# A change to a kernel

A Trainium2 kernel in Tile. Each change is traced through the code before it is run; then its result is given, and at the end why.

## The inputs

From the reference program:

~~~python
D_MODEL = 2048
BATCH = 1
SEQ = 256
DEPTH = 2
DEC_BATCH = 1
DEC_SEQ = 32
PAST_LEN = 256
CHUNK = 64
N_AB_LAYERS = (DEPTH + 1) // 2
N_ATT_LAYERS = DEPTH // 2
RMS_EPS = 1e-6
MIX_WIDTH = D_MODEL
H_RET = 4
DV_RET = MIX_WIDTH // 2 // H_RET
DK_RET = DV_RET
H_GLA = 4
DV_GLA = MIX_WIDTH // 2 // H_GLA
DK_GLA = DV_GLA // 2
GLA_GATE_RANK = 16
GLA_GATE_TAU = 16.0
ROPE_BASE = 10000.0
AB_SPLIT = (H_RET * DK_RET, H_RET * DK_RET, H_RET * DV_RET, H_RET * DV_RET,
            H_GLA * DK_GLA, H_GLA * DK_GLA, H_GLA * DV_GLA, H_GLA * DV_GLA, GLA_GATE_RANK)
AB_IN_WIDTH = 2 * H_RET * DK_RET + 2 * H_RET * DV_RET + 2 * H_GLA * DK_GLA + 2 * H_GLA * DV_GLA + GLA_GATE_RANK
H_ATT = 16
DH_ATT = MIX_WIDTH // H_ATT
LEFT_CHUNKS = 8
MAX_REL = 256
NEG_INF = -1e30
D_FF = 5632
CONV_W = 3
kernel_name = "hybrid_streaming_retention_gla_chunkattn_convffn_step"
~~~

The reference program's inputs, by name, type and shape:

~~~text
x_prompt: float32 [1, 256, 2048]
x_sample: float32 [1, 32, 2048]
state_ret: float32 [1, 1, 4, 256, 256]
state_gla: float32 [1, 1, 4, 128, 256]
cache_attn_k: float32 [1, 1, 256, 16, 128]
cache_attn_v: float32 [1, 1, 256, 16, 128]
state_ffn_conv: float32 [2, 1, 2, 5632]
norm_mix_g: float32 [2, 2048]
w_in_ab: float32 [1, 2048, 7184]
gla_gate_w2: float32 [1, 16, 512]
gla_gate_b: float32 [1, 512]
ret_norm_g: float32 [1, 256]
gla_norm_g: float32 [1, 256]
w_out_ab: float32 [1, 2048, 2048]
w_qkv_att: float32 [1, 2048, 6144]
rel_bias_att: float32 [1, 16, 513]
w_out_att: float32 [1, 2048, 2048]
norm_ffn_g: float32 [2, 2048]
w_ffn_up: float32 [2, 2048, 11264]
ffn_conv_w: float32 [2, 3, 5632]
ffn_conv_b: float32 [2, 5632]
w_ffn_down: float32 [2, 5632, 2048]
norm_final_g: float32 [2048]
~~~

## The kernel

This version passes the check below.

~~~python
import numpy as np
import concourse.bass as bass
from concourse import mybir
F32 = mybir.dt.float32
F32R = mybir.dt.float32r
U32 = mybir.dt.uint32
AF = mybir.ActivationFunctionType
ALU = mybir.AluOpType
PSUM = bass.MemoryType.PSUM
P = 128
D = 2048
KD = D // P
TP = 256
TS = 32
T = TP + TS
FF = 5632
NF = FF // P
HALF = NF // 2
EPS = 1e-6
H_RET = 4
H_GLA = 4
H_ATT = 16
RANK = 16
WCH = 8
LEVELS = (128, 64, 32, 16, 8, 4, 2)
RELW = 2 * 256 + 1 + TS
NEG = -1e30
QA, KA, VA, GA, QB, KB, VB, GB = 0, 8, 16, 24, 32, 36, 40, 48
class Trunk:
    def __init__(self, tc, a, ctx):
        self.tc, self.nc, self.a = tc, tc.nc, a
        pool = lambda name, bufs, **kw: ctx.enter_context(tc.tile_pool(name=name, bufs=bufs, **kw))
        self.cp = pool("const", 1)
        self.wp = pool("wts", 4)
        self.sp = pool("small", 2)
        self.acc_ps = pool("acc", 4, space=PSUM)
        self.mm_ps = pool("mm", 4, space=PSUM)
    def const(self, name, shape, dt=F32, src=None, eng=None):
        t = self.cp.tile(shape, dt, name=name, tag=name)
        if src is not None:
            (eng or self.nc.gpsimd).dma_start(t, src)
        return t
    def weights(self, src, n, lo=False):
        nc = self.nc
        w = self.wp.tile([P, WCH, P], F32, name="w", tag="w", bufs=4)[:, :n, :]
        h = self.wp.tile([P, WCH, P], F32R, name="wh", tag="wh", bufs=3)[:, :n, :]
        l = self.wp.tile([P, WCH, P], F32R, name="wl", tag="wl", bufs=3)[:, :n, :]
        nc.sync.dma_start(w, src)
        nc.scalar.copy(h, w)
        nc.vector.tensor_tensor(l, w, h.bitcast(F32), op=ALU.subtract)
        return h, l
    def project(self, src, xh, xl, nk, k0=0, chunks=None, part=None, ps=None):
        if ps is None:
            ps = self.acc_ps.tile([P, 512], F32, name="acc", tag="acc")[:, :T]
        chunks = chunks or range(0, nk, WCH)
        for c in chunks if part is None else chunks[part : part + 1]:
            n = min(WCH, nk - c)
            h, l = self.weights(src[:, k0 + c : k0 + c + n, :], n)
            for j in range(n):
                first, last = c == chunks[0] and j == 0, c == chunks[-1] and j == n - 1
                self.passes(ps, h[:, j, :], l[:, j, :], xh[c + j], xl[c + j], first, last)
        return ps
    def input_product(self, w):
        return self.project(w, self.xh, self.xl, KD)
    def passes(self, ps, h, l, xh, xl, first, last):
        nc = self.nc
        nc.tensor.matmul(ps, lhsT=h, rhs=xh, start=first, stop=False)
        nc.tensor.matmul(ps, lhsT=h, rhs=xl, start=False, stop=False)
        nc.tensor.matmul(ps, lhsT=l, rhs=xh, start=False, stop=last)
    def first_project(self, src, x):
        nc = self.nc
        ps = self.acc_ps.tile([P, 512], F32, name="acc", tag="acc")[:, :T]
        for c in range(0, KD, WCH):
            cuts = (0, 2, 8) if c == 0 else (8, 12, 16)
            for i, j in zip(cuts, cuts[1:]):
                nc.sync.dma_start(x[:, i:j, :], self.a["xT"][:, i:j, :])
                if j == cuts[1]:
                    h, l = self.weights(src[:, c : c + WCH, :], WCH)
            for j in range(WCH):
                k = c + j
                self.gain_in(k, 0)
                self.passes(ps, h[:, j, :], l[:, j, :], self.xh[k], self.xl[k], k == 0, k == KD - 1)
        return ps
    def first_squares(self, x):
        nc, sq = self.nc, x
        for c in range(0, KD, 4):
            nc.scalar.activation(sq[:, c : c + 4, :], x[:, c : c + 4, :], AF.Square)
            if c:
                nc.vector.tensor_tensor(sq[:, 0:4, :], sq[:, 0:4, :], sq[:, c : c + 4, :], op=ALU.add)
        nc.vector.tensor_tensor(sq[:, 0:2, :], sq[:, 0:2, :], sq[:, 2:4, :], op=ALU.add)
        nc.vector.tensor_tensor(sq[:, 0, :], sq[:, 0, :], sq[:, 1, :], op=ALU.add)
        self.ssq = sq[:, 0, :]
    def mm(self):
        return self.mm_ps.tile([P, 512], F32, name="mm", tag="mm")
    def split(self, h, l, v):
        self.nc.scalar.copy(h, v)
        self.nc.vector.tensor_tensor(l, v, h.bitcast(F32), op=ALU.subtract)
    def rsqrt(self, out, ms_ps, inv_n, p=P, n=T, tag="rs"):
        nc = self.nc
        v = self.sp.tile([p, n], F32, name="rv", tag=tag + "v", bufs=1)
        s = self.sp.tile([p, n], F32, name="rsq", tag=tag + "s", bufs=1)
        y = self.sp.tile([p, n], F32, name="ry", tag=tag + "y", bufs=1)
        nc.vector.tensor_scalar(v, ms_ps, inv_n, EPS, op0=ALU.mult, op1=ALU.add)
        nc.scalar.activation(s, v, AF.Sqrt)
        nc.vector.reciprocal(y, s)
        nc.vector.tensor_tensor(s, y, y, op=ALU.mult)
        nc.vector.scalar_tensor_tensor(s, s, -0.5, v, op0=ALU.mult, op1=ALU.mult)
        nc.vector.scalar_tensor_tensor(out, s, 1.5, y, op0=ALU.add, op1=ALU.mult)
    def norm_in(self, k, n):
        self.gain_in(k, n)
        self.square_in(k)
    def gain_in(self, k, n):
        nc = self.nc
        g = self.gains[:, n, k : k + 1]
        nc.scalar.activation(self.xh[k], self.x[k], AF.Copy, scale=g)
        nc.vector.scalar_tensor_tensor(
            self.xl[k], self.x[k], g, self.xh[k].bitcast(F32), op0=ALU.mult, op1=ALU.subtract
        )
    def square_in(self, k, apart=False):
        nc = self.nc
        if apart:
            self.sq_last = self.sp.tile([P, T], F32, name="sql", tag="sq", bufs=2)
            nc.scalar.activation(self.sq_last, self.x[k], AF.Square)
        elif k == 0:
            self.ssq = self.sp.tile([P, T], F32, name="ssq", tag="ssq", bufs=2)
            nc.scalar.activation(self.ssq, self.x[k], AF.Square)
        else:
            sq = self.sp.tile([P, T], F32, name="sq", tag="sq", bufs=2)
            nc.scalar.activation(sq, self.x[k], AF.Square)
            nc.vector.tensor_tensor(self.ssq, self.ssq, sq, op=ALU.add)
    def norm_stat(self):
        nc = self.nc
        m = T // 3
        ps = self.mm()
        parts = [self.ssq] + ([self.sq_last] if self.sq_last is not None else [])
        for t in range(3):
            for i, x in enumerate(parts):
                nc.tensor.matmul(
                    ps[:m, t : t + 1], lhsT=x[:, t * m : (t + 1) * m], rhs=self.ones[:, :1],
                    start=i == 0, stop=i == len(parts) - 1,
                )
        r = self.sp.tile([m, 3], F32, name="rn", tag="rn", bufs=1)
        self.rsqrt(r, ps[:m, :3], 1.0 / D, m, 3, "rn")
        d = self.sp.tile([m, 3, m], F32, name="rd", tag="rd", bufs=1)
        for t in range(3):
            nc.vector.tensor_scalar(d[:, t, :], self.ident[:m, :m], r[:, t : t + 1], None, op0=ALU.mult)
        ps = self.mm()[:, :T]
        for t in range(3):
            nc.tensor.matmul(
                ps[:, t * m : (t + 1) * m], lhsT=self.ones[:m, :], rhs=d[:, t, :], start=True, stop=True
            )
        nc.scalar.copy(self.R, ps)
    def run(self, ctx):
        nc, a = self.nc, self.a
        self.xh = [self.const(f"xh{k}", [P, T], F32R) for k in range(KD)]
        self.xl = [self.const(f"xl{k}", [P, T], F32R) for k in range(KD)]
        self.R = self.const("R", [P, T])
        self.ones = self.const("ones", [P, P])
        nc.vector.memset(self.ones, 1.0)
        self.gains = self.const("gains", [P, 5, KD], F32, a["gains"], nc.scalar)
        self.sq_last = None
        with self.tc.tile_pool(name="in", bufs=1) as pool:
            sums = self.start(pool)
        bp = ctx.enter_context(self.tc.tile_pool(name="b", bufs=1))
        self.bh = [bp.tile([P, T], F32R, name=f"bh{k}", tag=f"bh{k}") for k in range(KD)]
        self.bl = [bp.tile([P, T], F32R, name=f"bl{k}", tag=f"bl{k}") for k in range(KD)]
        with self.tc.tile_pool(name="ab", bufs=1) as pool:
            self.ab_mixer(pool, *sums)
        with self.tc.tile_pool(name="x", bufs=1) as xp:
            x = xp.tile([P, KD, T], F32, name="x", tag="x")
            self.x = [x[:, k, :] for k in range(KD)]
            for k in range(0, KD, 4):
                nc.sync.dma_start(x[:, k : k + 4, :], a["xT"][:, k : k + 4, :])
            self.out_proj(a["w_out_ab"], 1, (WCH, 0))
            with self.tc.tile_pool(name="f0", bufs=2) as pool:
                self.ffn(pool, 0, 2)
            with self.tc.tile_pool(name="c", bufs=2) as pool:
                self.chain(
                    [self.att_head(pool, hd) for hd in range(H_ATT)],
                    lambda: self.out_start(a["w_out_att"], (0, WCH)),
                )
            self.out_proj(a["w_out_att"], 3, (0, WCH))
            with self.tc.tile_pool(name="f1", bufs=2) as pool:
                self.ffn(pool, 1, 4)
    def chain(self, heads, tail):
        next(heads[0])
        for i, h in enumerate(heads):
            next(h)
            if i + 1 < len(heads):
                next(heads[i + 1])
            else:
                tail()
            next(h, None)
    def out_start(self, w, chunks):
        self.started = [self.project(w[m], self.bh, self.bl, KD, chunks=chunks, part=0) for m in range(2)]
    def start(self, pool):
        nc, a = self.nc, self.a
        w = a["w_in"]
        x_in = self._one(pool, "x_in", [P, KD, T])
        wlo = self._one(pool, "wlo", [P, KD, RANK], a["w_lo"])
        self.x = [x_in[:, k, :] for k in range(KD)]
        k0 = self.first_project(w[KB], x_in)
        lo_ps = self.acc_ps.tile([P, 512], F32, name="acc", tag="acc")[:, :T]
        for c in range(0, KD, WCH):
            h = self.wp.tile([P, WCH, P], F32R, name="wh", tag="wh", bufs=3)
            nc.gpsimd.memset(h.bitcast(F32)[:, :, 2 * RANK :], 0.0)
            src = wlo[:, c : c + WCH, :]
            nc.scalar.copy(h[:, :, :RANK], src)
            nc.vector.tensor_tensor(
                h[:, :, RANK : 2 * RANK], src, h[:, :, :RANK].bitcast(F32), op=ALU.subtract
            )
            for j in range(WCH):
                k = c + j
                nc.tensor.matmul(lo_ps, lhsT=h[:, j, :], rhs=self.xh[k], start=k == 0, stop=False)
                nc.tensor.matmul(lo_ps, lhsT=h[:, j, :], rhs=self.xl[k], start=False, stop=k == KD - 1)
        q0 = self.input_product(w[QB])
        self.first_squares(x_in)
        self.ident = self.const("ident", [P, P], F32, a["ident"])
        self.norm_stat()
        return k0, q0, lo_ps
    def out_proj(self, w, n, chunks):
        for m in range(KD):
            if m < len(self.started):
                ps = self.project(w[m], self.bh, self.bl, KD, chunks=chunks, part=1, ps=self.started[m])
            else:
                ps = self.project(w[m], self.bh, self.bl, KD, chunks=chunks)
            self.nc.vector.tensor_tensor(self.x[m], self.x[m], ps, op=ALU.add)
            self.norm_in(m, n)
        self.norm_stat()
    def ffn(self, pool, layer, n):
        nc, a = self.nc, self.a
        convp = self._one(pool, "convp", [P, NF, 4], a["convp"][:, layer])
        hist = self._one(pool, "hist", [P, NF, 2], a["hist"][:, layer])
        conv_out = self._one(pool, "conv_out", [P, NF, 4])
        gps = [self._one(pool, f"gp{i}", [P, T + 4]) for i in range(3)]
        for gp in gps:
            nc.gpsimd.memset(gp[:, 0:2], 0.0)
        bh = self.bh + [self._one(pool, f"bh{k}", [P, T], None, F32R) for k in range(KD, HALF)]
        bl = self.bl + [self._one(pool, f"bl{k}", [P, T], None, F32R) for k in range(KD, HALF)]
        up, down = a["w_ffn_up"][layer], a["w_ffn_down"][layer]
        last = layer == 1
        for half in range(2):
            for fl in range(HALF):
                f = half * HALF + fl
                g = self.input_product(up[f])
                u = self.input_product(up[NF + f])
                gp = gps[f % 3]
                nc.gpsimd.tensor_copy(gp[:, TP + 2 : TP + 4], hist[:, f, :])
                nc.vector.tensor_tensor(gp[:, 2 : TP + 2], g[:, :TP], self.R[:, :TP], op=ALU.mult)
                nc.vector.tensor_tensor(gp[:, TP + 4 :], g[:, TP:], self.R[:, TP:], op=ALU.mult)
                nc.gpsimd.tensor_copy(conv_out[:, f, 0:2], gp[:, TP : TP + 2])
                nc.gpsimd.tensor_copy(conv_out[:, f, 2:4], gp[:, T + 2 : T + 4])
                cw = convp[:, f, :]
                W = T + 2
                gc = pool.tile([P, W], F32, name="gc", tag="gc")
                nc.vector.tensor_scalar(gc, gp[:, 0:W], cw[:, 0:1], cw[:, 3:4], op0=ALU.mult, op1=ALU.add)
                for w in (1, 2):
                    nc.vector.scalar_tensor_tensor(
                        gc, gp[:, w : w + W], cw[:, w : w + 1], gc, op0=ALU.mult, op1=ALU.add
                    )
                s = pool.tile([P, W], F32, name="sg", tag="sg")
                nc.scalar.activation(s, gc, AF.Silu)
                v = pool.tile([P, T], F32, name="v", tag="v")
                nc.vector.tensor_tensor(v, u, self.R, op=ALU.mult)
                nc.vector.tensor_tensor(v[:, :TP], v[:, :TP], s[:, :TP], op=ALU.mult)
                nc.vector.tensor_tensor(v[:, TP:], v[:, TP:], s[:, TP + 2 :], op=ALU.mult)
                self.split(bh[fl], bl[fl], v)
            if last and half == 1:
                nc.scalar.activation(self.R[:, :1], self.R[:, :1], AF.Sqrt)
            if half == 1:
                nc.gpsimd.dma_start(a["conv_out"][:, layer], conv_out)
            for m in range(KD):
                ps = self.project(down[m], bh, bl, HALF, half * HALF)
                nc.vector.tensor_tensor(self.x[m], self.x[m], ps, op=ALU.add)
                if half == 1:
                    if last:
                        self.square_in(m, m == KD - 1)
                        if m < KD - 1:
                            nc.scalar.activation(self.x[m], self.x[m], AF.Copy, scale=self.gains[:, n, m : m + 1])
                    else:
                        self.norm_in(m, n)
        self.norm_stat()
        if last:
            y = pool.tile([P, KD, T], F32, name="y", tag="y", bufs=1)
            cuts = (0, 2, 6, 11, 16)
            for i, j in zip(cuts, cuts[1:]):
                for k in range(i, j):
                    if k == KD - 1:
                        nc.vector.scalar_tensor_tensor(
                            y[:, k, :], self.x[k], self.gains[:, n, k : k + 1], self.R, op0=ALU.mult, op1=ALU.mult
                        )
                        continue
                    eng = nc.gpsimd if k % 3 == 1 else nc.vector
                    eng.tensor_tensor(y[:, k, :], self.x[k], self.R, op=ALU.mult)
                nc.sync.dma_start(a["yT"][:, i:j, :], y[:, i:j, :])
    def gate(self, pool, w, i):
        z = pool.tile([P, T], F32, name=f"gz{i}", tag=f"gz{i}", bufs=1)
        self.nc.vector.tensor_tensor(z, self.input_product(w), self.R, op=ALU.mult)
        return z
    def head_out(self, pool, o, gates, hd, g):
        nc = self.nc
        sq = pool.tile([P, T], F32, name="hsq", tag="hsq", bufs=1)
        sq2 = pool.tile([P, T], F32, name="hsq2", tag="hsq2", bufs=1)
        nc.scalar.activation(sq, o[0], AF.Square)
        nc.scalar.activation(sq2, o[1], AF.Square)
        nc.vector.tensor_tensor(sq, sq, sq2, op=ALU.add)
        ps = self.mm()[:, :T]
        nc.tensor.matmul(ps, lhsT=self.ones, rhs=sq, start=True, stop=True)
        rstd = pool.tile([P, T], F32, name="hr", tag="hr", bufs=2)
        self.rsqrt(rstd, ps, 1.0 / 256)
        for i in range(2):
            z = gates[i]
            nc.scalar.activation(z, z, AF.Silu)
            on = pool.tile([P, T], F32, name="on", tag="on", bufs=2)
            nc.vector.scalar_tensor_tensor(on, o[i], g[:, i : i + 1], rstd, op0=ALU.mult, op1=ALU.mult)
            nc.vector.tensor_tensor(on, on, z, op=ALU.mult)
            self.split(self.bh[2 * hd + i], self.bl[2 * hd + i], on)
    def to_tokens(self, pool, feats, name, width, scale=None, bufs=1):
        nc = self.nc
        out = pool.tile([P, 3, width], F32, name=name, tag=name, bufs=bufs)
        for t in range(3):
            n = P if t < 2 else TS
            ps = self.mm()
            for i, f in enumerate(feats):
                nc.tensor.transpose(ps[:n, i * P : (i + 1) * P], f[:, t * P : t * P + n], self.ident)
            if scale is None:
                nc.scalar.copy(out[:n, t, :], ps[:n, :width])
            else:
                nc.vector.tensor_scalar(out[:n, t, :], ps[:n, :width], scale[:n, t : t + 1], None, op0=ALU.mult)
        return out
    def scaled(self, pool, ps, name, scale=None, rev=False):
        nc = self.nc
        z = pool.tile([P, T], F32, name=name, tag=name)
        if scale is None:
            nc.vector.tensor_tensor(z[:, ::-1] if rev else z, ps, self.R, op=ALU.mult)
        else:
            nc.vector.scalar_tensor_tensor(z, ps, scale, self.R, op0=ALU.mult, op1=ALU.mult)
        return z
    def ab_mixer(self, pool, k0, q0, lo_ps):
        nc, a = self.nc, self.a
        w = a["w_in"]
        one = lambda name, shape, src=None, dt=F32: self._one(pool, name, shape, src, dt)
        la = [one("lah", [P, 3, 512], None, F32R), one("lal", [P, 3, 512], None, F32R)]
        lvl = one("lvl", [P, 9, P], None, F32R)
        for i, n in ((0, 8), (8, 1)):
            f = self.wp.tile([P, WCH, P], F32, name="w", tag="w", bufs=4)[:, :n, :]
            nc.sync.dma_start(f, a["lvl"][:, i : i + n, :])
            nc.scalar.copy(lvl[:, i : i + n, :], f)
        masks = one("masks", [P, 7, 64], a["masks"], U32)
        eyem = self.ident.bitcast(U32)
        w2 = one("w2", [2 * RANK + 1, 512], a["w2"])
        lo = one("lo", [2 * RANK + 1, T])
        nc.vector.memset(lo, 1.0)
        nc.vector.tensor_tensor(lo[: 2 * RANK], lo_ps[: 2 * RANK], self.R[: 2 * RANK], op=ALU.mult)
        hg = one("hg", [P, 2, 2], a["hg"])
        def gates():
            e = pool.tile([P, 9, T], F32, name="E", tag="E").rearrange("p l t -> p (l t)")
            z = []
            for t in range(3):
                n = P if t < 2 else TS
                z.append((self.mm()[:n], e[:n, t * 512 : (t + 1) * 512], n))
                ps, x, _ = z[t]
                nc.tensor.matmul(ps, lhsT=lo[:, t * P : t * P + n], rhs=w2, start=True, stop=True)
                nc.scalar.activation(x, ps, AF.Abs)
            for _, x, _ in z:
                nc.scalar.activation(x, x, AF.Exp, scale=-1.0)
            for _, x, _ in z:
                nc.scalar.activation(x, x, AF.Ln, bias=1.0)
            for t, (ps, x, n) in enumerate(z):
                nc.vector.scalar_tensor_tensor(x, ps, 0.0, x, op0=ALU.min, op1=ALU.subtract)
                self.split(la[0][:n, t, :], la[1][:n, t, :], x)
        late = {}
        def ret(hd):
            if hd == 0:
                late["cos"], late["sin"] = one("cosR", [P, T], a["cos"]), one("sinR", [P, T], a["sin"])
                for t in late.values():
                    nc.vector.tensor_tensor(t, t, self.R, op=ALU.mult)
                late["kdec"] = one("kdec", [P, H_RET, 3], a["kdec"])
                late["qdec"] = one("qdec", [P, H_RET, TS], a["qdec"])
            yield from self.ret_head(pool, hd, w, late["cos"], late["sin"], late["kdec"], late["qdec"], hg)
        heads = [
            self.gla_head(pool, hd, w, la, lvl, masks, eyem, hg, (k0, q0, gates) if hd == 0 else None)
            for hd in range(H_GLA)
        ] + [ret(hd) for hd in range(H_RET)]
        self.chain(heads, lambda: self.out_start(a["w_out_ab"], (WCH, 0)))
    def _one(self, pool, name, shape, src=None, dt=F32):
        t = pool.tile(shape, dt, name=name, tag=name, bufs=1)
        if src is not None:
            self.nc.gpsimd.dma_start(t, src)
        return t
    def gla_head(self, pool, hd, w, la, lvl, masks, eyem, hg, first):
        nc, a = self.nc, self.a
        k = first[0] if first else self.input_product(w[KB + hd])
        k = self.scaled(pool, k, "k0")
        q = first[1] if first else self.input_product(w[QB + hd])
        q = self.scaled(pool, q, "q0", P**-0.5)
        yield
        v = [self.scaled(pool, self.input_product(w[VB + 2 * hd]), "v0")]
        if first:
            first[2]()
        v.append(self.scaled(pool, self.input_product(w[VB + 2 * hd + 1]), "v1"))
        z = [self.gate(pool, w[GB + 2 * hd], 0)] if first else []
        vt = self.to_tokens(pool, v, "vt", 256, bufs=2)
        st = pool.tile([P, 256], F32, name="st", tag="st")
        nc.gpsimd.dma_start(st, a["state_gla"][hd])
        E = pool.tile([P, 9, T], F32, name="E", tag="E", bufs=1)
        d = slice(hd * P, (hd + 1) * P)
        def decay(ps, t, n, m):
            for i in range(2):
                nc.tensor.matmul(ps, lhsT=la[i][:n, t, d], rhs=m, start=i == 0, stop=i == 1)
        for t in range(2):
            c = slice(t * P, (t + 1) * P)
            ps = self.mm()
            decay(ps, t, P, lvl[:, 0:4, :])
            nc.scalar.activation(E[:, 0:4, c], ps.rearrange("p (l t) -> p l t", l=4), AF.Exp)
            ps = self.mm()
            if t == 0:
                decay(ps[:, :384], t, P, lvl[:, 4:7, :])
                decay(ps[:, 384:], t, P, lvl[:, 8, :])
            else:
                decay(ps, t, P, lvl[:, 4:8, :])
            nc.scalar.activation(E[:, 4:8, c], ps.rearrange("p (l t) -> p l t", l=4), AF.Exp)
        ps = self.mm()
        decay(ps[:, :P], 1, P, lvl[:, 8, :])
        decay(ps[:, P : P + 7 * TS], 2, TS, lvl[:TS, 2:9, :TS])
        nc.scalar.activation(E[:, 8, P:TP], ps[:, :P], AF.Exp)
        nc.scalar.activation(
            E[:, 2:9, TP:], ps[:, P : P + 7 * TS].rearrange("p (l t) -> p l t", l=7), AF.Exp
        )
        z.append(self.gate(pool, w[GB + 2 * hd + len(z)], len(z)))
        pT = [pool.tile([P, T - t * P], F32, name=f"pT{t}", tag=f"pT{t}") for t in range(2)]
        pS = pool.tile([TS, TS], F32, name="pS", tag="pS")
        nc.gpsimd.memset(pT[0][:, :P], 0.0)
        nc.gpsimd.memset(pT[1][:, :P], 0.0)
        nc.gpsimd.memset(pS, 0.0)
        sc = [self.mm(), self.mm(), self.mm()]
        halves = lambda x, l: x.rearrange("p (b two h) -> p b two h", two=2, h=l // 2)
        for i, l in enumerate(LEVELS):
            n = T if l <= TS else TP
            qk = pool.tile([P, T], F32, name="qk", tag="qk", bufs=3)
            for s, src in ((0, k), (1, q)):
                nc.vector.tensor_tensor(
                    halves(qk[:, :n], l)[:, :, s, :],
                    halves(src[:, :n], l)[:, :, s, :],
                    halves(E[:, i, :n], l)[:, :, s, :],
                    op=ALU.mult,
                )
            for t in range(2 if l > TS else 3):
                m = P if t < 2 else TS
                x = qk[:, t * P : t * P + m]
                rhs = halves(x, l)[:, :, 1, :]
                o = sc[t][:m, i * 64 : i * 64 + m // 2]
                nc.tensor.matmul(o, lhsT=x, rhs=rhs, start=True, stop=True)
        for t in range(3):
            m = P if t < 2 else TS
            dst = pT[t][:, :P] if t < 2 else pS
            for i, l in enumerate(LEVELS):
                if l > m:
                    continue
                hv = halves(dst, l)[:, :, 1, :]
                shape = dict(h=l // 2)
                nc.vector.copy_predicated(
                    hv,
                    masks[:m, i, : m // 2].rearrange("p (b h) -> p b h", **shape),
                    sc[t][:m, i * 64 : i * 64 + m // 2].rearrange("p (b h) -> p b h", **shape),
                )
        qk = pool.tile([P, T], F32, name="qk", tag="qk", bufs=3)
        nc.vector.tensor_tensor(qk[:, :P], k[:, :P], E[:, 7, :P], op=ALU.mult)
        nc.vector.tensor_tensor(qk[:, P:], q[:, P:], E[:, 7, P:], op=ALU.mult)
        ps = self.mm()
        nc.tensor.matmul(ps[:, :P], lhsT=qk[:, :P], rhs=qk[:, P:TP], start=True, stop=True)
        for t in range(3):
            m = P if t < 2 else TS
            c = slice(t * P, t * P + m)
            dst = pT[t][:, :P] if t < 2 else pS
            nc.tensor.matmul(ps[:m, P + t * P : P + t * P + m], lhsT=k[:, c], rhs=q[:, c], start=True, stop=True)
        nc.scalar.copy(pT[0][:, P:TP], ps[:, :P])
        for t in range(3):
            m = P if t < 2 else TS
            dst = pT[t][:, :P] if t < 2 else pS
            nc.vector.copy_predicated(dst, eyem[:m, :m], ps[:m, P + t * P : P + t * P + m])
        if not first:
            z.append(self.gate(pool, w[GB + 2 * hd + 1], 1))
        o = []
        for i in range(2):
            c = slice(i * P, (i + 1) * P)
            po = self.mm()[:, :T]
            nc.tensor.matmul(po[:, :TP], lhsT=vt[:, 0, c], rhs=pT[0][:, :TP], start=True, stop=False)
            nc.tensor.matmul(po[:, P:TP], lhsT=vt[:, 1, c], rhs=pT[1][:, :P], start=False, stop=True)
            nc.tensor.matmul(po[:, TP:], lhsT=vt[:TS, 2, c], rhs=pS, start=True, stop=False)
            nc.tensor.matmul(po[:, TP:], lhsT=st[:, c], rhs=qk[:, TP:], start=False, stop=True)
            ob = pool.tile([P, T], F32, name=f"o{i}", tag=f"o{i}", bufs=2)
            nc.scalar.copy(ob, po)
            o.append(ob)
        kf = pool.tile([P, T], F32, name="kf", tag="kf", bufs=1)
        nc.vector.tensor_scalar(kf[:, :P], qk[:, :P], E[:, 7, TP - 1 : TP], None, op0=ALU.mult)
        nc.vector.tensor_tensor(kf[:, P:], k[:, P:], E[:, 8, P:], op=ALU.mult)
        kft = self.to_tokens(pool, [kf], "kt", P)
        ps = self.mm()
        for t in range(2):
            nc.tensor.matmul(ps[:, :256], lhsT=kft[:, t, :], rhs=vt[:, t, :], start=t == 0, stop=t == 1)
        nc.tensor.matmul(ps[:, 256:], lhsT=kft[:TS, 2, :], rhs=vt[:TS, 2, :], start=True, stop=True)
        so = pool.tile([P, 2, 256], F32, name="so", tag="so", bufs=1)
        nc.scalar.copy(so[:, 0, :], ps[:, :256])
        nc.vector.scalar_tensor_tensor(
            so[:, 1, :], st, E[:, 7, T - 1 : T], ps[:, 256:], op0=ALU.mult, op1=ALU.add
        )
        nc.gpsimd.dma_start(a["gla_out"][hd], so)
        yield
        self.head_out(pool, o, z, 4 + hd, hg[:, 1, :])
    def ret_head(self, pool, hd, w, cosR, sinR, kdec, qdec, hg):
        nc, a = self.nc, self.a
        dec = pool.tile([P, 416], F32, name="dec", tag="dec")
        nc.gpsimd.dma_start(dec, a["dec"][hd])
        st = pool.tile([P, 2, 256], F32, name="st", tag="st")
        nc.gpsimd.dma_start(st, a["state_ret"][hd])
        def rope(base, name):
            z = [self.input_product(w[base + 2 * hd + i]) for i in range(2)]
            out = [pool.tile([P, T], F32, name=f"{name}{i}", tag=f"{name}{i}") for i in range(2)]
            for i, op in ((0, ALU.subtract), (1, ALU.add)):
                tmp = pool.tile([P, T], F32, name="rt", tag="rt", bufs=2)
                nc.vector.tensor_tensor(out[i], z[i], cosR, op=ALU.mult)
                nc.vector.tensor_tensor(tmp, z[1 - i], sinR, op=ALU.mult)
                nc.vector.tensor_tensor(out[i], out[i], tmp, op=op)
            return out
        k = rope(KA, "k")
        q = rope(QA, "q")
        yield
        v = [
            self.scaled(pool, self.input_product(w[VA + 2 * hd + i]), f"v{i}")
            for i in range(2)
        ]
        kt = self.to_tokens(pool, k, "kt", 256, kdec[:, hd, :])
        ps = self.mm()
        for i in range(2):
            nc.tensor.matmul(ps[:, :TP], lhsT=k[i][:, :P], rhs=q[i][:, :TP], start=i == 0, stop=i == 1)
        for i in range(2):
            nc.tensor.matmul(ps[:, TP : TP + P], lhsT=k[i][:, P:TP], rhs=q[i][:, P:TP], start=i == 0, stop=i == 1)
        for i in range(2):
            nc.tensor.matmul(ps[:TS, 384:416], lhsT=k[i][:, TP:], rhs=q[i][:, TP:], start=i == 0, stop=i == 1)
        pT = pool.tile([P, 416], F32, name="pT0", tag="pT0")
        nc.vector.tensor_tensor(pT[:, :384], ps[:, :384], dec[:, :384], op=ALU.mult)
        nc.vector.tensor_tensor(pT[:TS, 384:], ps[:TS, 384:416], dec[:TS, 384:], op=ALU.mult)
        qs = pool.tile([P, 2, TS], F32, name="qs", tag="qs")
        for i in range(2):
            nc.vector.tensor_tensor(qs[:, i, :], q[i][:, TP:], qdec[:, hd, :], op=ALU.mult)
        z = [self.gate(pool, w[GA + 2 * hd], 0)]
        vt = self.to_tokens(pool, v, "vt", 256, bufs=2)
        z.append(self.gate(pool, w[GA + 2 * hd + 1], 1))
        o = []
        for i in range(2):
            c = slice(i * P, (i + 1) * P)
            po = self.mm()[:, :T]
            nc.tensor.matmul(po[:, :TP], lhsT=vt[:, 0, c], rhs=pT[:, :TP], start=True, stop=False)
            nc.tensor.matmul(po[:, P:TP], lhsT=vt[:, 1, c], rhs=pT[:, TP : TP + P], start=False, stop=True)
            nc.tensor.matmul(po[:, TP:], lhsT=vt[:TS, 2, c], rhs=pT[:TS, 384:], start=True, stop=False)
            for j in range(2):
                nc.tensor.matmul(po[:, TP:], lhsT=st[:, j, c], rhs=qs[:, j, :], start=False, stop=j == 1)
            ob = pool.tile([P, T], F32, name=f"o{i}", tag=f"o{i}", bufs=2)
            nc.scalar.copy(ob, po)
            o.append(ob)
        so = pool.tile([P, 2, 2, 256], F32, name="so", tag="so", bufs=1)
        g32 = float(np.float32(np.exp(TS * np.log1p(-(2.0 ** (-5.0 - hd))))))
        for i in range(2):
            c = slice(i * P, (i + 1) * P)
            ps = self.mm()
            for t in range(2):
                nc.tensor.matmul(ps[:, :256], lhsT=kt[:, t, c], rhs=vt[:, t, :], start=t == 0, stop=t == 1)
            nc.tensor.matmul(ps[:, 256:], lhsT=kt[:TS, 2, c], rhs=vt[:TS, 2, :], start=True, stop=True)
            nc.scalar.copy(so[:, 0, i, :], ps[:, :256])
            nc.vector.scalar_tensor_tensor(
                so[:, 1, i, :], st[:, i, :], g32, ps[:, 256:], op0=ALU.mult, op1=ALU.add
            )
        nc.gpsimd.dma_start(a["ret_out"][hd], so)
        yield
        self.head_out(pool, o, z, hd, hg[:, 0, :])
    def att_head(self, pool, hd):
        nc, a = self.nc, self.a
        w = a["w_qkv"]
        scale = P**-0.5
        X = mybir.AxisListType.X
        kc = pool.tile([P, TP], F32, name="kc", tag="kc")
        vc = pool.tile([P, 2, P], F32, name="vc", tag="vc")
        nc.gpsimd.dma_start(kc, a["cache_k"][hd])
        nc.gpsimd.dma_start(vc, a["cache_v"][hd])
        bias = pool.tile([P, TP], F32, name="bias", tag="bias")
        bias_s = pool.tile([TS, T], F32, name="bias_s", tag="bias_s")
        rel = a["rel"]
        toep = lambda n, m, c: bass.AP(rel.tensor, rel.offset + hd * RELW + c, [[1, n], [1, m]])
        nc.gpsimd.dma_start(bias, toep(P, TP, 256 - 127))
        nc.gpsimd.dma_start(bias_s, toep(TS, T, 256 - 31))
        nc.gpsimd.memset(bias[:64, :64], NEG)
        q = self.scaled(pool, self.input_product(w[hd]), "aq", scale)
        k = self.scaled(pool, self.input_product(w[16 + hd]), "ak", rev=True)
        nc.gpsimd.dma_start(a["k_out"][hd], k)
        yield
        v = self.scaled(pool, self.input_product(w[32 + hd]), "av", rev=True)
        nc.gpsimd.dma_start(a["v_out"][hd], v)
        vt = pool.tile([P, 3, P], F32, name="avt", tag="avt")
        ps = self.mm()
        nc.tensor.transpose(ps[:, :P], v[:, TS : TS + P], self.ident)
        nc.tensor.transpose(ps[:, P:TP], v[:, TS + P :], self.ident)
        nc.tensor.transpose(ps[:TS, TP : TP + P], v[:, :TS], self.ident)
        nc.scalar.copy(vt[:, 0:2, :], ps[:, :TP].rearrange("p (t d) -> p t d", t=2))
        nc.scalar.copy(vt[:TS, 2, :], ps[:TS, TP : TP + P])
        ps = self.mm()
        nc.tensor.matmul(ps[:, :P], lhsT=q[:, :P], rhs=k[:, TS + P :], start=True, stop=True)
        nc.tensor.matmul(ps[:, P:384], lhsT=q[:, P:TP], rhs=k[:, TS:], start=True, stop=True)
        pss = self.mm()[:TS]
        nc.tensor.matmul(pss[:, :TS], lhsT=q[:, TP:], rhs=k[:, :TS], start=True, stop=True)
        nc.tensor.matmul(pss[:, TS:T], lhsT=q[:, TP:], rhs=kc, start=True, stop=True)
        s = pool.tile([P, 384], F32, name="as", tag="as")
        ss = pool.tile([TS, T], F32, name="ass", tag="ass")
        mx = pool.tile([P, 3], F32, name="mx", tag="mx")
        sm = pool.tile([P, 3], F32, name="sm", tag="sm")
        nc.vector.memset(mx, 0.0)
        nc.vector.memset(sm, 1.0)
        nc.vector.tensor_tensor(s[:, :P], ps[:, :P], bias[:, :P], op=ALU.add)
        nc.vector.tensor_tensor(s[:, P:], ps[:, P:384], bias, op=ALU.add)
        nc.vector.tensor_tensor(ss, pss[:, :T], bias_s, op=ALU.add)
        parts = ((s[:, :P], P, 0), (s[:, P:], P, 1), (ss, TS, 2))
        for x, n, i in parts:
            nc.vector.tensor_reduce(mx[:n, i : i + 1], x, axis=X, op=ALU.max, negate=True)
        for x, n, i in parts:
            nc.scalar.activation(x, x, AF.Exp, bias=mx[:n, i : i + 1], accum_out=sm[:n, i : i + 1])
        nc.vector.reciprocal(sm, sm)
        for x, n, i in parts:
            nc.vector.tensor_scalar(x, x, sm[:n, i : i + 1], None, op0=ALU.mult)
        yield
        p0 = pool.tile([P, T], F32, name="ap0", tag="ap0")
        p1 = pool.tile([P, P + TS], F32, name="ap1", tag="ap1")
        p2 = pool.tile([TS, TS], F32, name="ap2", tag="ap2")
        ps = self.mm()
        small = self.ident[:TS, :TS]
        nc.tensor.transpose(ps[:, :P], s[:, :P], self.ident)
        nc.tensor.transpose(ps[:, P:TP], s[:, TP:384], self.ident)
        nc.tensor.transpose(ps[:, TP:T], ss[:, TS + P :], small)
        nc.scalar.copy(p0, ps[:, :T])
        ps = self.mm()
        nc.tensor.transpose(ps[:, :P], s[:, P:TP], self.ident)
        nc.tensor.transpose(ps[:, P : P + TS], ss[:, TS : TS + P], small)
        nc.tensor.transpose(ps[:TS, P + TS : P + 2 * TS], ss[:, :TS], small)
        nc.scalar.copy(p1, ps[:, : P + TS])
        nc.scalar.copy(p2, ps[:TS, P + TS : P + 2 * TS])
        po = self.mm()[:, :T]
        nc.tensor.matmul(po[:, :TP], lhsT=vt[:, 1, :], rhs=p0[:, :TP], start=True, stop=False)
        nc.tensor.matmul(po[:, P:TP], lhsT=vt[:, 0, :], rhs=p1[:, :P], start=False, stop=True)
        nc.tensor.matmul(po[:, TP:], lhsT=vc[:, 1, :], rhs=p0[:, TP:], start=True, stop=False)
        nc.tensor.matmul(po[:, TP:], lhsT=vc[:, 0, :], rhs=p1[:, P:], start=False, stop=False)
        nc.tensor.matmul(po[:, TP:], lhsT=vt[:TS, 2, :], rhs=p2, start=False, stop=True)
        self.split(self.bh[hd], self.bl[hd], po)
def _tiles(w):
    k, m = w.shape
    return np.ascontiguousarray(w.reshape(k // P, P, m // P, P).transpose(2, 1, 0, 3))
def _cols(v):
    v = v.reshape(*v.shape[:-1], v.shape[-1] // P, P)
    return np.moveaxis(v, -1, 0)
def _constants():
    f32 = np.float32
    half = 128
    inv = (10000.0 ** (-(np.arange(half, dtype=f32) / f32(half)).astype(np.float64))).astype(f32)
    pos = np.arange(T, dtype=f32)
    ang = (inv[:, None] * pos[None, :]).astype(f32).astype(np.float64)
    c = {"cos": np.cos(ang).astype(f32), "sin": np.sin(ang).astype(f32)}
    c["ident"] = np.eye(P, dtype=f32)
    s, t = np.arange(P)[:, None], np.arange(P)[None, :]
    lvl = np.zeros((P, 9, P), f32)
    masks = np.zeros((P, 7, 64), np.uint32)
    for i, l in enumerate(LEVELS):
        mid = t // l * l + l // 2
        behind = t >= mid
        lvl[:, i] = np.where(behind, (s >= mid) & (s <= t), (s > t) & (s < mid))
        m = (s // l == t // l) & (s < mid) & behind
        masks[:, i] = m[:, behind[0]]
    lvl[:, 7] = s <= t
    lvl[:, 8] = s > t
    c["lvl"], c["masks"] = lvl / f32(16.0), masks
    lg = np.log1p(-(2.0 ** (-5.0 - np.arange(H_RET))))
    dec = np.zeros((H_RET, P, 416))
    kdec = np.zeros((P, H_RET, 3))
    qdec = np.zeros((P, H_RET, TS))
    j = np.arange(P)[:, None]
    for h in range(H_RET):
        for lo, i, j0 in ((0, np.arange(TP), 0), (TP, np.arange(P, TP), P), (384, np.arange(TS), 0)):
            diff = i[None, :] - (j0 + j)
            dec[h, :, lo : lo + len(i)] = np.where(diff >= 0, np.exp(np.maximum(diff, 0) * lg[h]), 0.0) / 16
        kdec[:, h, 0] = np.exp((TP - 1 - np.arange(P)) * lg[h]) / 16
        kdec[:, h, 1] = np.exp((P - 1 - np.arange(P)) * lg[h]) / 16
        kdec[:, h, 2] = np.exp(np.maximum(TS - 1 - np.arange(P), 0) * lg[h]) / 16
        qdec[:, h, :] = np.exp((np.arange(TS) + 1.0) * lg[h])
    c["dec"], c["kdec"], c["qdec"] = dec.astype(f32), kdec.astype(f32), qdec.astype(f32)
    return c
_OUTS = {
    "yT": (P, KD, T),
    "ret_out": (H_RET, P, 2, 2, 256),
    "gla_out": (H_GLA, P, 2, 256),
    "k_out": (H_ATT, P, T),
    "v_out": (H_ATT, P, T),
    "conv_out": (P, 2, NF, 4),
}
def kernel(**inputs):
    from contextlib import ExitStack
    import concourse.bacc as bacc
    import concourse.tile as tile
    from concourse.bass_utils import run_bass_kernel_spmd
    x = {k: np.asarray(v) for k, v in inputs.items()}
    arr = dict(_constants())
    xt = np.concatenate([x["x_prompt"][0], x["x_sample"][0]], axis=0)
    arr["xT"] = xt.T.reshape(KD, P, T).transpose(1, 0, 2)
    g = np.stack(
        [x["norm_mix_g"][0], x["norm_ffn_g"][0], x["norm_mix_g"][1], x["norm_ffn_g"][1], x["norm_final_g"]]
    )
    arr["gains"] = _cols(g)
    arr["w_in"] = _tiles(x["w_in_ab"][0][:, : 56 * P])
    arr["w_lo"] = x["w_in_ab"][0][:, 56 * P :].reshape(KD, P, RANK).transpose(1, 0, 2)
    arr["w_out_ab"] = _tiles(x["w_out_ab"][0])
    arr["w_qkv"] = _tiles(x["w_qkv_att"][0])
    arr["w_out_att"] = _tiles(x["w_out_att"][0])
    arr["w_ffn_up"] = np.stack([_tiles(w) for w in x["w_ffn_up"]])
    arr["w_ffn_down"] = np.stack([_tiles(w) for w in x["w_ffn_down"]])
    arr["w2"] = np.concatenate([x["gla_gate_w2"][0], x["gla_gate_w2"][0], x["gla_gate_b"]], axis=0)
    arr["hg"] = _cols(np.concatenate([x["ret_norm_g"], x["gla_norm_g"]], axis=0))
    cp = np.concatenate([x["ffn_conv_w"], x["ffn_conv_b"][:, None]], axis=1)
    arr["convp"] = _cols(cp).transpose(0, 1, 3, 2)
    arr["hist"] = _cols(x["state_ffn_conv"][:, 0]).transpose(0, 1, 3, 2)
    arr["state_ret"] = x["state_ret"][0, 0].reshape(H_RET, 2, P, 256).transpose(0, 2, 1, 3)
    arr["state_gla"] = x["state_gla"][0, 0]
    arr["cache_k"] = x["cache_attn_k"][0, 0, ::-1].transpose(1, 2, 0)
    arr["cache_v"] = x["cache_attn_v"][0, 0, ::-1].reshape(2, P, H_ATT, P).transpose(2, 1, 0, 3)
    rel = x["rel_bias_att"][0]
    arr["rel"] = np.concatenate([rel, np.repeat(rel[:, -1:], TS, axis=1)], axis=1)
    arr = {k: np.ascontiguousarray(v) for k, v in arr.items()}
    nc = bacc.Bacc("TRN2", target_bir_lowering=False, num_devices=1)
    aps = {
        k: nc.dram_tensor(f"in_{k}", v.shape, mybir.dt.from_np(v.dtype), kind="ExternalInput").ap()
        for k, v in arr.items()
    }
    for k, s in _OUTS.items():
        aps[k] = nc.dram_tensor(f"out_{k}", s, F32, kind="ExternalOutput").ap()
    with tile.TileContext(nc) as tc, ExitStack() as ctx:
        Trunk(tc, aps, ctx).run(ctx)
    r = run_bass_kernel_spmd(nc, [{f"in_{k}": v for k, v in arr.items()}], core_ids=[0])
    o = {k: np.asarray(r.results[0][f"out_{k}"]) for k in _OUTS}
    y = o["yT"].transpose(2, 1, 0).reshape(T, D)
    ret = o["ret_out"].transpose(2, 0, 3, 1, 4).reshape(2, 1, 1, H_RET, 256, 256)
    gla = o["gla_out"].transpose(2, 0, 1, 3).reshape(2, 1, 1, H_GLA, P, 256)
    kk = o["k_out"][:, :, ::-1].transpose(2, 0, 1)[None, None]
    vv = o["v_out"][:, :, ::-1].transpose(2, 0, 1)[None, None]
    cv = o["conv_out"].reshape(P, 2, NF, 2, 2).transpose(3, 1, 4, 2, 0).reshape(2, 2, 1, 2, FF)
    out = (
        y[None, :TP], y[None, TP:], ret[0], gla[0], kk[:, :, :TP], vv[:, :, :TP], cv[0],
        ret[1], gla[1], kk[:, :, TP:], vv[:, :, TP:], cv[1],
    )
    return tuple(np.ascontiguousarray(z) for z in out)
~~~

## The check

Each version is built for the chip and then run in the instruction-level simulator with its race detector on. The run must end, and the outputs must be finite and agree with the reference within bounds. A version can fail by a data race, a semaphore race, a deadlock, NaN or inf, wrong values, a read of memory that it has not written, or a refusal by the build. The simulator fills memory that was never written with NaN and refuses most reads of bytes that still belong to an earlier tile. Tile gives a tile its slot at its first write; tiles of one tag take their slots in the order in which the code first writes them, while other ready work may be reordered; a deadlock over slots is found when the kernel is built. The race detector takes semaphore waits and drains, with what follows from them, as order. Queue order serves between TensorE's matmuls and transposes, except in the row-tile case below; on another engine it does not order a compute instruction's write after an earlier compute instruction's read, whatever the distance. It also counts as data races, when nothing orders them, two engines on one PSUM bank and 32-partition quadrant, reads included; two matmuls from different row tiles of one tiling mode into one bank and quadrant; and two Pool instructions in which different Q7 cores both read or both write the same 16 partitions, the cores being counted from each operand's start partition. A wait on an engine's compute instruction covers its earlier compute instructions. Most reads of SBUF or PSUM bytes last written under another tensor's name are refused, padding included.

## Change 1, to the kernel above

~~~diff
--- before.py
+++ after.py
@@ -176,21 +176,22 @@
                 self.ffn(pool, 0, 2)
             with self.tc.tile_pool(name="c", bufs=2) as pool:
                 self.chain(
-                    [self.att_head(pool, hd) for hd in range(H_ATT)],
+                    [self.att_head(pool, hd) for hd in range(H_ATT)], 3,
                     lambda: self.out_start(a["w_out_att"], (0, WCH)),
                 )
             self.out_proj(a["w_out_att"], 3, (0, WCH))
             with self.tc.tile_pool(name="f1", bufs=2) as pool:
                 self.ffn(pool, 1, 4)
-    def chain(self, heads, tail):
-        next(heads[0])
-        for i, h in enumerate(heads):
-            next(h)
-            if i + 1 < len(heads):
-                next(heads[i + 1])
-            else:
-                tail()
-            next(h, None)
+    def chain(self, heads, front, tail):
+        for _ in range(front):
+            next(heads[0])
+        for h, n in zip(heads, heads[1:] + [None]):
+            for i in range(front):
+                if n is not None:
+                    next(n)
+                elif i == 0:
+                    tail()
+                next(h, None)
     def out_start(self, w, chunks):
         self.started = [self.project(w[m], self.bh, self.bl, KD, chunks=chunks, part=0) for m in range(2)]
     def start(self, pool):
@@ -382,7 +383,7 @@
             self.gla_head(pool, hd, w, la, lvl, masks, eyem, hg, (k0, q0, gates) if hd == 0 else None)
             for hd in range(H_GLA)
         ] + [ret(hd) for hd in range(H_RET)]
-        self.chain(heads, lambda: self.out_start(a["w_out_ab"], (WCH, 0)))
+        self.chain(heads, 2, lambda: self.out_start(a["w_out_ab"], (WCH, 0)))
     def _one(self, pool, name, shape, src=None, dt=F32):
         t = pool.tile(shape, dt, name=name, tag=name, bufs=1)
         if src is not None:
@@ -400,7 +401,6 @@
             first[2]()
         v.append(self.scaled(pool, self.input_product(w[VB + 2 * hd + 1]), "v1"))
         z = [self.gate(pool, w[GB + 2 * hd], 0)] if first else []
-        vt = self.to_tokens(pool, v, "vt", 256, bufs=2)
         st = pool.tile([P, 256], F32, name="st", tag="st")
         nc.gpsimd.dma_start(st, a["state_gla"][hd])
         E = pool.tile([P, 9, T], F32, name="E", tag="E", bufs=1)
@@ -428,6 +428,7 @@
             E[:, 2:9, TP:], ps[:, P : P + 7 * TS].rearrange("p (l t) -> p l t", l=7), AF.Exp
         )
         z.append(self.gate(pool, w[GB + 2 * hd + len(z)], len(z)))
+        vt = self.to_tokens(pool, v, "vt", 256, bufs=2)
         pT = [pool.tile([P, T - t * P], F32, name=f"pT{t}", tag=f"pT{t}") for t in range(2)]
         pS = pool.tile([TS, TS], F32, name="pS", tag="pS")
         nc.gpsimd.memset(pT[0][:, :P], 0.0)
@@ -596,19 +597,20 @@
         yield
         v = self.scaled(pool, self.input_product(w[32 + hd]), "av", rev=True)
         nc.gpsimd.dma_start(a["v_out"][hd], v)
-        vt = pool.tile([P, 3, P], F32, name="avt", tag="avt")
-        ps = self.mm()
-        nc.tensor.transpose(ps[:, :P], v[:, TS : TS + P], self.ident)
-        nc.tensor.transpose(ps[:, P:TP], v[:, TS + P :], self.ident)
-        nc.tensor.transpose(ps[:TS, TP : TP + P], v[:, :TS], self.ident)
-        nc.scalar.copy(vt[:, 0:2, :], ps[:, :TP].rearrange("p (t d) -> p t d", t=2))
-        nc.scalar.copy(vt[:TS, 2, :], ps[:TS, TP : TP + P])
+        yield
         ps = self.mm()
         nc.tensor.matmul(ps[:, :P], lhsT=q[:, :P], rhs=k[:, TS + P :], start=True, stop=True)
         nc.tensor.matmul(ps[:, P:384], lhsT=q[:, P:TP], rhs=k[:, TS:], start=True, stop=True)
         pss = self.mm()[:TS]
         nc.tensor.matmul(pss[:, :TS], lhsT=q[:, TP:], rhs=k[:, :TS], start=True, stop=True)
         nc.tensor.matmul(pss[:, TS:T], lhsT=q[:, TP:], rhs=kc, start=True, stop=True)
+        vt = pool.tile([P, 3, P], F32, name="avt", tag="avt")
+        pv = self.mm()
+        nc.tensor.transpose(pv[:, :P], v[:, TS : TS + P], self.ident)
+        nc.tensor.transpose(pv[:, P:TP], v[:, TS + P :], self.ident)
+        nc.tensor.transpose(pv[:TS, TP : TP + P], v[:, :TS], self.ident)
+        nc.scalar.copy(vt[:, 0:2, :], pv[:, :TP].rearrange("p (t d) -> p t d", t=2))
+        nc.scalar.copy(vt[:TS, 2, :], pv[:TS, TP : TP + P])
         s = pool.tile([P, 384], F32, name="as", tag="as")
         ss = pool.tile([TS, T], F32, name="ass", tag="ass")
         mx = pool.tile([P, 3], F32, name="mx", tag="mx")
@@ -642,6 +644,7 @@
         nc.tensor.transpose(ps[:TS, P + TS : P + 2 * TS], ss[:, :TS], small)
         nc.scalar.copy(p1, ps[:, : P + TS])
         nc.scalar.copy(p2, ps[:TS, P + TS : P + 2 * TS])
+        yield
         po = self.mm()[:, :T]
         nc.tensor.matmul(po[:, :TP], lhsT=vt[:, 1, :], rhs=p0[:, :TP], start=True, stop=False)
         nc.tensor.matmul(po[:, P:TP], lhsT=vt[:, 0, :], rhs=p1[:, :P], start=False, stop=True)
~~~

### Trace

**Step 1. Hunks.**
- H1: the attention `chain` call gains `front=3`.
- H2: `chain` is rewritten: `front` calls of `next(heads[0])`, then per pair `front` rounds of `next(n)` followed by `next(h, None)`; `tail()` at `i == 0` of the last head.
- H3: the `ab_mixer` call gains `front=2`; pool "ab" has `bufs=1`.
- H4/H5: in `gla_head`, `vt = self.to_tokens(...)` moves below the `E` activations and the gate; tags "vt" (2), "v0"/"v1" (1), "mm" (4).
- H6: in `att_head`, a `yield` follows `v`; the `avt` transposes move after the score matmuls into `pv`, a third "mm" tile.
- H7: a `yield` before `po`. Pool "c" has `bufs=2`.

**Step 2. `ab` order, front=2.** Each head has two yields: segment A (k, q), B (body), C (`head_out`).
- Prologue: A0, B0.
- Pair (0,1): i=0: A1, C0; i=1: B1, then `next(h0, None)` returns None.
- Pair (3,4): A4 (`ret(0)`), C3, B4.
- Last (7, None): i=0: `tail()`, C7; i=1: nothing.

The old order was A0, B0, A1, C0, B1, A2, C1, …, B7, tail, C7. The sequences are identical. Each head gets exactly two plain `next` calls, against two yields, so no StopIteration escapes. H3 leaves the trace unchanged.

**Step 3. Moved `vt` in `gla_head`.** Is `vt` read before it is written? Its first read is `lhsT=vt[:, 0, c]` in the `po` loop, below the new position.

Does any "mm" tile span the move? The three `gates()` tiles have their last reader at `scalar_tensor_tensor(x, ps, 0.0, x, ...)` inside `gates()`. The five decay tiles are each read by their Exp activation directly. `to_tokens` takes three "mm" tiles, each freed by its `nc.scalar.copy`, before `sc = [self.mm(), self.mm(), self.mm()]` is written. In trace order the peak stays at `sc`'s 3, within the four slots.

`v0`/`v1` are still read within B(h); B(h+1) rewrites them later. The gate `gz0`, now written before `vt`, waits for its previous reader in C(h-1), which is traced earlier and does not depend on `vt`. No cycle forms.

**Step 4. Attention order, front=3.** Four yields give five segments: A (kc, vc, bias, q, k), B (v), C (scores, vt, softmax), D (p0/p1/p2), E (po, split).
- Prologue: A0, B0, C0.
- Pair (0,1): A1, D0; B1, E0; C1, None.
- Pair (7,8): A8, D7; B8, E7; C8.
- Last (15, None): `tail()`, D15; E15; None.

Every head runs all five segments: three through `next(n)` (head 0 through `next(heads[0])`), two through `next(h, None)`. E falls off the generator's end, and the default absorbs it. All sixteen `self.split(self.bh[hd], self.bl[hd], po)` are traced.

**Step 5. SBUF slots, two per tag.** The sequence around head h is A(h+1), D(h), B(h+1), E(h), C(h+1), A(h+2).
- `kc`, `bias`, `bias_s`, `aq`, `ak`: written in A(h), last read in C(h). A(h+2) comes after C(h+1), so at most two are live.
- `vc`: written in A(h), last read in E(h) by `lhsT=vc[:, 0, :]`. Is a third `vc` needed before E(h)? A(h+1) takes the second slot; A(h+2) is traced after E(h). Two suffice.
- `av`: written in B(h), read by the `v_out` DMA and the transposes in C(h), both before B(h+1).
- `avt`: written in C(h), read in E(h), which precedes C(h+1).
- `as`/`ass`: C(h) to D(h). `ap0..2`: D(h) to E(h), with only B(h+1) between.

No tag needs a slot whose release lies later in the trace. No tag or shape is new, so SBUF use does not grow.

**Step 6. "mm" slots.** Segment C writes `ps`, `pss`, `pv`: three of four. Does `pv` wait on a tile freed only later? At C(h+1) the previous tiles are D(h)'s two (freed by the p0/p1/p2 copies) and E(h)'s `po` (freed by `split`), all traced earlier. `ps` and `pss` are freed by the bias adds, which need the bias DMAs and the `bias` memset from A. No "mm" tile lives across a yield: both new yields sit just before a `self.mm()`. Total banks remain 4 + 4 = 8.

**Step 7. The rename to `pv`.** Do the later reads of `ps` still see scores? The lines `tensor_tensor(s[:, :P], ps[:, :P], ...)` and `ps[:, P:384]` use the name `ps`, which the moved block no longer rebinds. All `pv` reads are covered by writes: columns 0:128 and 128:256 on 128 partitions, 256:384 on `:TS` partitions, matching `pv[:, :TP]` and `pv[:TS, TP : TP + P]`. `vt[:TS, 2, :]` is the only part of plane 2 that E reads.

**Step 8. Bank collisions.** The Trainium skill, "PSUM — Partial Sum Buffer", states that two engines on one bank and quadrant collide, reads included. `pv` is its own tile, padded to a bank; TensorE writes it and only ScalarE reads it, while VectorE reads `ps` and `pss` in other banks. The three `pv` transposes all read `v` from partition 0 with 128 partitions, so they are not from different row tiles. In E the matmul with `lhsT=vt[:TS, 2, :]` starts at partition 0 like its neighbours, row position 0; that block is textually unchanged and, for every head but the last, its preceding TensorE instruction in the trace, from B(h+1), writes an "acc" bank.

Accumulation in `po` stays one contiguous run of five matmuls, with no foreign `start=True` entering that bank.

**Step 9. `tail()` and "acc".** `out_start(..., (0, WCH))` with `part=0` reads `bh[0..7]`, `bl[0..7]`. At that point E0 through E14 are traced, so heads 0–7 are written. It holds two "acc" tiles open through D15 and E15, which use only "mm". `out_proj` part 1 reads `bh[8..15]` after E15. The "acc" tiles in A and B are each consumed at once by `scaled`. The weight tags rotate inside `project` as before.

**Step 10. GpSimd neighbours.** The Pool order per head is still the four input DMAs, `memset(bias[:64, :64], NEG)`, `k_out`, `v_out`; segments C, D and E add no Pool instruction. The memset starts at partition 0 each time and follows the DMA into the same tile, a tracked write-after-write. No explicit wait was removed by any hunk.

**Step 11. Forecast.** The `ab` order is unchanged, the `vt` move crosses no reader, and the attention pipeline fits every tag's slots. The riskiest new access is `vc`, now held from A(h) across A(h+1) and B(h+1) to E(h); it is closed by `bufs=2` in `tile_pool(name="c", bufs=2)` and by E(h) preceding A(h+2) in `chain`. The version is expected to pass.

Verdict before the run: it passes the check (chance of passing: 91 in 100).

### Result

The version passed the check.

## Why change 1 passed

A near version read memory that it had not written, or went out of bounds:

~~~text
RuntimeError: Attempt to read data for psum tensor mm_15351 (id: 332) accessed memory that's potentially conflicting with
  - mm_5004 (line 94, 
~~~

From that version to this one:

~~~diff
--- before.py
+++ after.py
@@ -606,10 +606,10 @@
         nc.tensor.matmul(pss[:, TS:T], lhsT=q[:, TP:], rhs=kc, start=True, stop=True)
         vt = pool.tile([P, 3, P], F32, name="avt", tag="avt")
-        ps = self.mm()
-        nc.tensor.transpose(ps[:, :P], v[:, TS : TS + P], self.ident)
-        nc.tensor.transpose(ps[:, P:TP], v[:, TS + P :], self.ident)
-        nc.tensor.transpose(ps[:TS, TP : TP + P], v[:, :TS], self.ident)
-        nc.scalar.copy(vt[:, 0:2, :], ps[:, :TP].rearrange("p (t d) -> p t d", t=2))
-        nc.scalar.copy(vt[:TS, 2, :], ps[:TS, TP : TP + P])
+        pv = self.mm()
+        nc.tensor.transpose(pv[:, :P], v[:, TS : TS + P], self.ident)
+        nc.tensor.transpose(pv[:, P:TP], v[:, TS + P :], self.ident)
+        nc.tensor.transpose(pv[:TS, TP : TP + P], v[:, :TS], self.ident)
+        nc.scalar.copy(vt[:, 0:2, :], pv[:, :TP].rearrange("p (t d) -> p t d", t=2))
+        nc.scalar.copy(vt[:TS, 2, :], pv[:TS, TP : TP + P])
         s = pool.tile([P, 384], F32, name="as", tag="as")
         ss = pool.tile([TS, T], F32, name="ass", tag="ass")
~~~

The exposed place is the moved transpose block in `att_head`. It now sits between the score matmuls, which write `ps[:, :P]` and `ps[:, P:384]`, and the bias adds that read them. `pv = self.mm()` keeps the name `ps` on the score tile, whose columns 0:384 are written on all 128 partitions.

The near version has `ps = self.mm()` there, so the adds read the transpose tile. Columns 0:256 are written on 128 partitions, but `ps[:TS, TP : TP + P]` covers columns 256:384 on partitions 0 to 31 only. `tensor_tensor(s[:, P:], ps[:, P:384], bias, op=ALU.add)` reads those columns on all 128 partitions, so 96 partitions by 128 columns still belong to an earlier tile. The message does not name the instruction, but the two versions differ only in this name, and this add is the only read that the name `ps` sends to unwritten bytes; the message lists `mm_5004` as a conflicting tile for the read of `mm_15351`. The rule comes from the check and the message: most reads of bytes last written under another tile are refused, this `tensor_tensor` read among them. In the kernel before the change the block preceded the scores' own `ps = self.mm()`, which rebound the name in time.

The deeper pipeline also holds: `vc` lives until the `po` matmuls, and `chain` traces them before a third `vc` is written, within `bufs=2`. The chip is not run.

The trace in hindsight. Step 7 decided it: the moved block no longer rebinds `ps`, and its reads match the `pv` writes. Steps 4 and 5 closed the slot question; the successful build settles that no slot cycle forms. Step 11 ranked `vc` as the riskiest access, while the near version's fault lies in the rename.

To carry over. When a block that assigns a reused name such as `ps = self.mm()` moves between a PSUM write and its readers, check which tile each later read of that name binds to. Then compare the partitions and columns read with those written in that tile.
